# A change to a kernel

A Trainium2 kernel in Tile. Each change is traced through the code before it is run; then its result is given, and at the end why.

## The inputs

From the reference program:

~~~python
D_MODEL = 2048
BATCH = 1
SEQ = 256
DEPTH = 1
MIX_WIDTH = D_MODEL
POOL_WIDTH = MIX_WIDTH // 2
POOL_WINDOWS = (2, 4, 8, 16)
POOL_GROUP = POOL_WIDTH // len(POOL_WINDOWS)
ATTN_WIDTH = MIX_WIDTH - POOL_WIDTH
HEAD_DIM = 128
N_HEADS = ATTN_WIDTH // HEAD_DIM
DILATED_PATTERNS = ((128, 1), (512, 4), (2048, 16))
MAX_WINDOW = max(w for w, _ in DILATED_PATTERNS)
Q_BLOCK = 128
IN_WIDTH = POOL_WIDTH + 3 * ATTN_WIDTH
D_FF = 4 * D_MODEL
NORM_EPS = 1e-6
N_MEM = 256
D_MIX = D_MODEL
D_DELTA = D_MIX // 2
D_CONV = D_MIX - D_DELTA
DN_HEADS = 8
DN_HEAD_DIM = D_DELTA // DN_HEADS
DN_CONV_W = 4
DN_CHUNK = 64
CF_CONV_W = 31
XA_HEADS = 4
XA_HEAD_DIM = D_MODEL // XA_HEADS
D_FF_2 = 4 * D_MODEL
EPS = 1e-6
D_IN = 4 * D_DELTA + 2 * DN_HEADS + 2 * D_CONV
_drawn_inputs = setup_inputs
def setup_inputs(seed=0):
    out = dict(first_inputs(seed))
    for name, value in second_inputs(seed + 1).items():
        if name != "x":
            out[name + "_2"] = value
    return out
def setup_inputs(seed=0):
    import zlib
    import numpy as np
    out = dict(_drawn_inputs(seed))
    spreads = {}
    factors = {'norm_mix_g_2': 3.596,
     'dn_norm_g_2': 8.0,
     'cf_dw_b_2': 3.221,
     'cf_ln_g_2': 20.3,
     'cf_ln_b_2': 23.556,
     'norm_xa_g_2': 8.0,
     'norm_mem_g_2': 8.0,
     'norm_mlp_g_2': 12.62,
     'norm_final_g_2': 22.649}
    for name, (base, spread) in spreads.items():
        noise = np.random.default_rng([zlib.crc32(name.encode()), seed]).standard_normal(out[name].shape)
        drawn = base * np.exp(spread * noise) if base else spread * noise
        out[name] = __import__('jax').numpy.asarray(drawn.astype(out[name].dtype))
    for name, factor in factors.items():
        out[name] = (out[name] * factor).astype(out[name].dtype)
    return out
~~~

## The kernel

This version passes the check below. Parts that the changes do not touch are left out, as marked.

~~~python
import math
from contextlib import ExitStack
import numpy as np
import concourse.bacc as bacc
import concourse.bass as bass
import concourse.tile as tile
from concourse import mybir
from concourse.bass_utils import run_bass_kernel_spmd
F32 = mybir.dt.float32
F32R = mybir.dt.float32r
I32 = mybir.dt.int32
AF = mybir.ActivationFunctionType
ALU = mybir.AluOpType
AX = mybir.AxisListType
D = 2048
T = 256
KT = D // 128
EPS = 1e-6
HEADS = 8
WINDOWS = (2, 4, 8, 16)
# ... lines 21 to 26 stand in the diff
    ("g_fin", 16), ("g_mix2", 16), ("g_dn", 1), ("cf_b", 8), ("ln_g", 8), ("ln_b", 8),
    ("g_xa", 16), ("g_mem", 16), ("g_mlp2", 16), ("g_fin2", 16),
    ("dn_w", 96), ("cf_w", 248), ("a_log", 8), ("dt_bias", 8),
# ... lines 30 to 36 left out
CON_COLS = [
    ("ident", 128), ("dist", 384), ("logc", 384), ("tri", 128), ("mid", 128),
    ("after", 128), ("causal", 128), ("winv", 16),
# ... lines 40 to 46 left out
def shape_constants():
    p = np.arange(128)
    c = np.zeros((128, NCON), np.float32)
    def put(name, v):
        o, w = CON_OFF[name]
        c[:, o:o + w] = v
# ... lines 53 to 66 left out
def build(ctx, tc, a):
    nc = tc.nc
    PSUM = bass.MemoryType.PSUM
    cp = ctx.enter_context(tc.tile_pool(name="cp", bufs=1))
    wp = ctx.enter_context(tc.tile_pool(name="wp", bufs=3))
    p2 = ctx.enter_context(tc.tile_pool(name="p2", bufs=50))
    tp = ctx.enter_context(tc.tile_pool(name="tp", bufs=3))
    mm = ctx.enter_context(tc.tile_pool(name="mm", bufs=4, space=PSUM))
    sm = ctx.enter_context(tc.tile_pool(name="sm", bufs=4, space=PSUM))
    dp = ctx.enter_context(tc.tile_pool(name="dp", bufs=1, space=bass.MemoryType.DRAM))
    X = cp.tile([128, KT, T], F32, name="X")
    vec = cp.tile([128, NVEC], F32, name="vec")
    con = cp.tile([128, NCON], F32, name="con")
    ones = cp.tile([128, 1], F32, name="ones")
    avg = cp.tile([128, 128], F32, name="avg")
    def V(name, i=None, n=1):
        o, w = VEC_OFF[name]
        if i is None:
            return vec[:, o:o + w]
        return vec[:, o + i:o + i + n]
    def C(name):
        o, w = CON_OFF[name]
        return con[:, o:o + w]
    ident = C("ident")
    def big(dt=F32, name="b"):
        return p2.tile([128, 512], dt, name=name, tag="p2")
    class Packed:
        def __init__(self, n, name):
            self.t = [big(F32, name) for _ in range((n + 1) // 2)]
# ... lines 96 to 102 stand in the diff
        return tp.tile([128, w], F32, name=tag, tag=f"{tag}{w}", bufs=bufs)
    def psum(name="ps"):
        return sm.tile([128, 512], F32, name=name, tag="sm")
    def mul(out, x, y, eng=None):
        (eng or nc.vector).tensor_mul(out, x, y)
    def add(out, x, y, eng=None):
        (eng or nc.vector).tensor_add(out, x, y)
    def stt(out, x, s, y, op0, op1):
        nc.vector.scalar_tensor_tensor(out=out, in0=x, scalar=s, in1=y, op0=op0, op1=op1)
    def wload(src):
        raw = wp.tile([128, 1024], F32, name="raw", tag="raw", bufs=5)
        nc.sync.dma_start(out=raw, in_=src)
        hi = wp.tile([128, 1024], F32R, name="wH", tag="wH", bufs=3)
        nc.scalar.copy(hi, raw)
        lo = wp.tile([128, 1024], F32R, name="wL", tag="wL", bufs=3)
        nc.vector.tensor_sub(lo, raw, hi.bitcast(F32))
        return hi, lo
    def split(src, scale=None, name="a"):
        t = big(F32R, name)
        if scale is None:
            nc.scalar.copy(t[:, :256], src)
            nc.vector.tensor_sub(t[:, 256:], src, t[:, :256].bitcast(F32))
        else:
            nc.scalar.activation(t[:, :256], src, AF.Copy, scale=scale)
            stt(t[:, 256:], src, scale, t[:, :256].bitcast(F32), ALU.mult, ALU.subtract)
        return t
    def halves(ps, p=128):
        c = tmp("c")
        nc.scalar.copy(c[:p], ps[:p, 256:])
# ... lines 132 to 137 stand in the diff
            ps = {f: mm.tile([128, 512], F32, name="mm", tag="mm") for f in group}
            for kg in range(nkg):
                for f in group:
                    hi, lo = wload(W(f, kg))
                    for k in range(8):
                        x = at[kg * 8 + k]
                        first = kg == 0 and k == 0
                        last = kg == nkg - 1 and k == 7
                        w = slice(k * 128, k * 128 + 128)
                        nc.tensor.matmul(ps[f], lhsT=hi[:, w], rhs=x, start=first, stop=False)
                        nc.tensor.matmul(ps[f][:, :256], lhsT=lo[:, w], rhs=x[:, :256],
# ... lines 149 to 154 stand in the diff
            for kg in range(8):
                hi, lo = wload(W(n, kg))
                for k in range(2):
                    x = at[kg * 2 + k]
                    first = kg == 0 and k == 0
                    last = kg == 7 and k == 1
                    w = slice(k * 512, k * 512 + 512)
                    for t in range(2):
                        xh = x[:, t * 128:t * 128 + 128]
                        xl = x[:, 256 + t * 128:256 + t * 128 + 128]
# ... lines 165 to 172 stand in the diff
        nc.vector.tensor_scalar(out=ri, in0=v.bitcast(I32), scalar1=1, scalar2=None,
                                op0=ALU.logical_shift_right)
        nc.vector.tensor_scalar(out=ri, in0=ri, scalar1=-1, scalar2=RSQRT_SEED,
                                op0=ALU.mult, op1=ALU.add)
        h = tiny(w, "h")
        nc.vector.tensor_scalar(out=h, in0=v, scalar1=-0.5, scalar2=None, op0=ALU.mult)
        t = tiny(w, "t")
        for _ in range(3):
            mul(t, r, r)
            mul(t, t, h)
            stt(r, t, 1.5, r, ALU.add, ALU.mult)
        return r
    class Stat:
        def __init__(self):
            self.acc = long("acc")
            self.n = 0
        def add_sq(self, src, scale=1.0):
            if self.n == 0:
                nc.scalar.activation(self.acc, src, AF.Square, scale=scale)
            else:
                q = tmp("sq")
                nc.scalar.activation(q, src, AF.Square, scale=scale)
                add(self.acc, self.acc, q, nc.gpsimd)
            self.n += 1
        def mean(self, n, eps=EPS):
            ps = psum()
            for t in range(2):
                nc.tensor.matmul(ps[:, t:t + 1], lhsT=self.acc[:, t * 128:t * 128 + 128], rhs=ones,
                                 start=True, stop=True)
            v = tiny(2, "v")
            nc.vector.tensor_scalar(out=v, in0=ps[:, :2], scalar1=1.0 / n, scalar2=eps,
                                    op0=ALU.mult, op1=ALU.add)
            return v
        def rstd(self, n):
            return rsqrt(self.mean(n), 2)
    def bcast(r):
        ps = psum()
        for t in range(2):
            nc.tensor.matmul(ps[:, t * 128:t * 128 + 128], lhsT=r[:, t:t + 1].to_broadcast([128, 128]),
                             rhs=ident, start=True, stop=True)
        b = long("rb")
        nc.scalar.copy(b, ps[:, :256])
        return b
# ... lines 216 to 226 left out
    at = [in_stage(k, V("g_mix", k), st) for k in range(KT)]
    r1 = st.rstd(D)
    r1b = bcast(r1)
# ... lines 230 to 235 left out
    def evac_u(f, ps):
# ... lines 237 to 255 left out
        if f % 2 == 1:
            for o in range(2):
# ... lines 258 to 262 left out
                nc.scalar.activation(yp[i], po[:, :256], AF.Copy, scale=V("pool_scale", i))
                stp.add_sq(yp[i])
            dcur.clear()
    gemm_f(lambda f, kg: a["w_in_f"][f, kg], [[f] for f in range(8)], at, evac_u)
    vt = [[None, None], [None, None]]
    def evac_v(n, t, ps):
        vt[t][n] = big(F32, "v")
        nc.scalar.activation(vt[t][n], ps, AF.Copy, scale=r1[:, t:t + 1])
    gemm_t(lambda n, kg: a["w_in_t"][n, kg], range(2), at, evac_v)
    ymix = [None] * 16
    def norm_out(raw, gname, st, base):
        rb = bcast(st.rstd(1024))
        for i in range(8):
            y = tmp("t")
            stt(y, raw[i], V(gname, i), rb, ALU.mult, ALU.mult)
            ymix[base + i] = split(y)
    norm_out(yp, "g_pool", stp, 0)
# ... lines 280 to 285 stand in the diff
        stt(t, C("dist"), -SLOPES[h], C("logc"), ALU.mult, ALU.add)
        ps = psum()
        nc.tensor.matmul(ps[:, :128], lhsT=q[:, :128], rhs=k[:, :128], start=True, stop=True)
        nc.tensor.matmul(ps[:, 128:384], lhsT=q[:, 128:], rhs=k, start=True, stop=True)
        stt(t, ps[:, :384], 128.0 ** -0.5, t, ALU.mult, ALU.add)
        m = tiny(2, "m")
        nc.vector.reduce_max(m[:, 0:1], t[:, :128], axis=AX.X)
        nc.vector.reduce_max(m[:, 1:2], t[:, 128:], axis=AX.X)
        nm = tiny(2, "nm")
        nc.vector.tensor_scalar(out=nm, in0=m, scalar1=-1.0, scalar2=None, op0=ALU.mult)
        p = big(F32, "ap")[:, :384]
        l = tiny(2, "l")
        nc.scalar.activation(p[:, :128], t[:, :128], AF.Exp, bias=nm[:, 0:1], accum_out=l[:, 0:1])
        nc.scalar.activation(p[:, 128:], t[:, 128:], AF.Exp, bias=nm[:, 1:2], accum_out=l[:, 1:2])
# ... lines 300 to 310 stand in the diff
        nc.tensor.matmul(po[:, 128:256], lhsT=vt[1][h // 4][:, c], rhs=pts[:, 256:], start=False, stop=True)
        nc.scalar.copy(ya[h], po[:, :256])
        sta.add_sq(ya[h])
    def evac_qk(f, ps):
        h, is_k = f % 8, f >= 16
        s = halves(ps)
        if not is_k:
            qk[h] = big(F32, "qk")
# ... lines 319 to 327 stand in the diff
    def residual(gain, rb=None, after=None):
        st = Stat()
        nxt = [None] * KT
        def evac(f, ps):
            s = halves(ps)
            if rb is not None:
                mul(s, s, rb)
            add(X[:, f, :], X[:, f, :], s)
            if gain is not None:
                nxt[f] = split(X[:, f, :], gain(f))
            st.add_sq(X[:, f, :])
            if after is not None:
                after(f)
        return evac, nxt, st
    ev, at, st = residual(lambda f: V("g_mlp", f))
    gemm_f(lambda f, kg: a["w_out_f"][f, kg], SPLIT4, ymix, ev)
    def mlp(w1, w2, at, st, gain, after=None):
        r = st.rstd(D)
        rr = tiny(2, "rr")
        mul(rr, r, r)
# ... lines 348 to 367 left out
    mul(gg, V("g_fin"), V("g_mix2"))
    stg = Stat()
    at, st = mlp("w_up_f", "w_down_f", at, st, lambda f: gg[:, f:f + 1],
                 lambda f: stg.add_sq(X[:, f, :], V("g_fin", f)))
    r1 = st.rstd(D)
    m2 = stg.mean(D, 0.0)
    v2 = tiny(2, "v2")
    mul(v2, r1, r1)
    mul(v2, v2, m2)
    nc.vector.tensor_scalar(out=v2, in0=v2, scalar1=EPS, scalar2=None, op0=ALU.add)
    r2 = rsqrt(v2, 2)
    mul(r2, r2, r1)
    r1b = bcast(r1)
    cb = bcast(r2)
    half_w = cp.tile([128, 345], F32, name="half_w")
    o = VEC_OFF["dn_w"][0]
    nc.vector.tensor_scalar(out=half_w[:, :344], in0=vec[:, o:o + 344], scalar1=0.5, scalar2=None,
                            op0=ALU.mult)
    nc.vector.tensor_scalar(out=half_w[:, 344:345], in0=V("g_dn"), scalar1=0.5, scalar2=None,
                            op0=ALU.mult)
# ... lines 388 to 412 stand in the diff
        return x.rearrange("p (t h) -> p t h", t=2)
    def ts(out, x, s1, s2, o0, o1=None):
        if o1 is None:
# ... lines 416 to 516 stand in the diff
            nc.tensor.matmul(sc[:, t * 256:t * 256 + 256], lhsT=kq[h][:, t * 128:t * 128 + 128],
# ... lines 518 to 526 stand in the diff
        x = tmp("xc")
        mul(x, s, cb, nc.gpsimd)
        yv = tmp("yc")
        nc.scalar.activation(yv, x, AF.Copy, scale=half_w[:, f * 4 + 3:f * 4 + 4])
        for j in range(1, 4):
            stt(yv[:, j:], x[:, :256 - j], half_w[:, f * 4 + 3 - j:f * 4 + 4 - j], yv[:, j:],
                ALU.mult, ALU.add)
        th = tmp("th")
        nc.scalar.activation(th, yv, AF.Tanh)
        if kind == 0:
            kq[h] = big(F32, "kq")
            out = kq[h][:, 256:]
# ... lines 539 to 559 stand in the diff
                nc.scalar.dma_start(
                    out=db[i, b * 4:b * 4 + 4].rearrange("u s c -> s u c"),
                    in_=MT[b].rearrange("p (u c) -> p u c", u=4)[32 * i:32 * i + 32, :, 32 * i:32 * i + 32])
        tb = wp.tile([64, 1024], F32, name="tb", tag="raw", bufs=5)
        nc.scalar.dma_start(out=tb, in_=db.rearrange("i u s c -> (i u) (s c)"))
        xb = wp.tile([64, 1024], F32, name="xb", tag="raw", bufs=5)
        nc.gpsimd.memset(xb, 0.0)
# ... lines 567 to 605 stand in the diff
                                     start=True, stop=True)
# ... lines 607 to 623 stand in the diff
                                 rhs=xt[64:128, u, 64:128], start=True, stop=True)
# ... lines 625 to 661 stand in the diff
        F = rsqrt(so, 2)
# ... lines 663 to 676 stand in the diff
        mul(x, s, cb, nc.gpsimd)
# ... lines 678 to 725 stand in the diff
    def evac_vm(n, t, ps):
# ... lines 727 to 756 stand in the diff
    sx = tiny(2, "sx")
    ts(sx, rx, 512.0 ** -0.5, None, ALU.mult)
# ... lines 759 to 764 stand in the diff
        for t in range(2):
            ps = psum()
            for j in range(4):
                nc.tensor.matmul(ps[:, :256], lhsT=qx[4 * h + j][:, t * 128:t * 128 + 128], rhs=km[4 * h + j],
                                 start=j == 0, stop=j == 3)
            m = tiny(1, "xm")
            nc.vector.reduce_max(m, ps[:, :256], axis=AX.X)
            mul(m, m, nsx[:, t:t + 1])
            l = tiny(1, "xl")
            pt_ = p[:, t * 256:t * 256 + 256]
# ... lines 775 to 780 stand in the diff
                nc.tensor.transpose(pp[:, m_ * 256 + t * 128:m_ * 256 + t * 128 + 128],
# ... lines 782 to 787 stand in the diff
                nc.tensor.matmul(po[:, :256], lhsT=vm[m_][h][:, j * 128:j * 128 + 128],
                                 rhs=pT[:, m_ * 256:m_ * 256 + 256], start=m_ == 0, stop=m_ == 1)
            xo[4 * h + j] = split(po[:, :256])
    def evac_q(f, ps):
        c = tmp("c")
        nc.scalar.copy(c, ps[:, 256:])
        if f % 2 == 0:
            qx[f] = big(F32, "qx")
            qx[f + 1] = qx[f][:, 256:]
# ... lines 797 to 804 stand in the diff
    rb = bcast(st.rstd(D))
    for f in range(16):
        o = tmp("t")
        stt(o, X[:, f, :], V("g_fin2", f), rb, ALU.mult, ALU.mult)
# ... lines 809 to 822 left out
def arrange(i):
# ... lines 824 to 839 left out
    return {
        "xT": feat(i["x"][0]),
        "memT": feat(i["mem_2"][0]).reshape(128, KT * T),
        "vec": np.ascontiguousarray(np.concatenate([parts[n] for n, _ in VEC_COLS], axis=1)),
# ... lines 844 to 850 left out
        "w_ba": np.ascontiguousarray(
            w_in2[:, 4096:4112].reshape(KT, 128, 16).transpose(1, 0, 2)).reshape(128, 256),
# ... lines 853 to 858 left out
def kernel(**inputs):
    arrays = arrange(inputs)
    nc = bacc.Bacc("TRN2", target_bir_lowering=False, num_devices=1)
# ... lines 862 to 868 stand in the diff
    o = r.results[0]["out"]
    return np.ascontiguousarray(o.transpose(1, 0, 2).reshape(D, T).T).reshape(1, T, D)
~~~

## The check

Each version is built for the chip and then run in the instruction-level simulator with its race detector on. The run must end, and the outputs must be finite and agree with the reference within bounds. A version can fail by a data race, a semaphore race, a deadlock, NaN or inf, wrong values, a read of memory that it has not written, or a refusal by the build. The simulator fills memory that was never written with NaN and refuses most reads of bytes that still belong to an earlier tile. Tile gives a tile its slot at its first write; tiles of one tag take their slots in the order in which the code first writes them, while other ready work may be reordered; a deadlock over slots is found when the kernel is built.

## Change 1, to the kernel above

~~~diff
--- before.py
+++ after.py
@@ -21,6 +21,7 @@
 PATTERNS = ((128, 1), (512, 4), (2048, 16))
 SLOPES = [2.0 ** (-8.0 * (h + 1) / HEADS) for h in range(HEADS)]
 NEG = -1.0e30
+NT = 14
 RSQRT_SEED = 0x5F3759DF
 VEC_COLS = [
     ("g_mix", 16), ("pool_scale", 8), ("g_pool", 8), ("g_attn", 8), ("g_mlp", 16),
@@ -96,7 +97,7 @@
         def __getitem__(self, i):
             return self.t[i // 2][:, (i % 2) * 256:(i % 2) * 256 + 256]
     def tmp(name="t", w=256, dt=F32):
-        return tp.tile([128, w], dt, name=name, tag="t", bufs=20)
+        return tp.tile([128, w], dt, name=name, tag="t", bufs=NT)
     def long(name):
         return tp.tile([128, 256], F32, name=name, tag="long", bufs=8)
     def tiny(w, tag="y", bufs=8):
@@ -132,6 +133,25 @@
         s = tmp("s")
         add(s[:p], ps[:p, :256], c[:p])
         return s
+    class Queue:
+        def __init__(self, width):
+            self.width, self.todo, self.active = width, [], []
+        def put(self, task):
+            self.todo.append(task)
+        def step(self):
+            while self.todo and len(self.active) < self.width:
+                self.active.append(self.todo.pop(0))
+            for g in list(self.active):
+                if next(g, STOP) is STOP:
+                    self.active.remove(g)
+        def drain(self):
+            while self.todo or self.active:
+                self.step()
+    STOP = object()
+    queues = []
+    def pump():
+        for q in queues:
+            q.step()
     def gemm_f(W, groups, at, evac):
         nkg = len(at) // 8
         for group in groups:
@@ -149,6 +169,7 @@
                                          start=False, stop=last)
             for f in group:
                 evac(f, ps[f])
+                pump()
     def gemm_t(W, ns, at, evac):
         for n in ns:
             ps = [mm.tile([128, 512], F32, name="mt", tag="mm") for _ in range(2)]
@@ -165,8 +186,11 @@
                         nc.tensor.matmul(ps[t], lhsT=xh, rhs=hi[:, w], start=first, stop=False)
                         nc.tensor.matmul(ps[t], lhsT=xh, rhs=lo[:, w], start=False, stop=False)
                         nc.tensor.matmul(ps[t], lhsT=xl, rhs=hi[:, w], start=False, stop=last)
+                if kg % 2 == 1 and kg < 7:
+                    pump()
             for t in range(2):
                 evac(n, t, ps[t])
+            pump()
     def rsqrt(v, w):
         r = tiny(w, "r")
         ri = r.bitcast(I32)
@@ -280,6 +304,8 @@
     qk = {}
     ya = Packed(8, "ya")
     sta = Stat()
+    attn_q = Queue(2)
+    queues.append(attn_q)
     def attention(h):
         q, k = qk[h][:, :256], qk[h][:, 256:]
         t = big(F32, "at")[:, :384]
@@ -300,11 +326,13 @@
         nc.vector.reciprocal(l, l)
         nc.scalar.activation(p[:, :128], p[:, :128], AF.Copy, scale=l[:, 0:1])
         nc.scalar.activation(p[:, 128:], p[:, 128:], AF.Copy, scale=l[:, 1:2])
+        yield
         pt = psum()
         for j in range(3):
             nc.tensor.transpose(pt[:, j * 128:j * 128 + 128], p[:, j * 128:j * 128 + 128], ident)
         pts = big(F32, "apt")[:, :384]
         nc.vector.tensor_copy(pts, pt[:, :384])
+        yield
         c = slice((h % 4) * 128, (h % 4) * 128 + 128)
         po = psum()
         nc.tensor.matmul(po[:, :256], lhsT=vt[0][h // 4][:, c], rhs=pts[:, :256], start=True, stop=False)
@@ -319,9 +347,10 @@
         o = 256 if is_k else 0
         mul(qk[h][:, o:o + 256], s, r1b)
         if is_k:
-            attention(h)
+            attn_q.put(attention(h))
     order = [[f] for h in range(8) for f in (8 + h, 16 + h)]
     gemm_f(lambda f, kg: a["w_in_f"][f, kg], order, at, evac_qk)
+    attn_q.drain()
     norm_out(ya, "g_attn", sta, 8)
     SPLIT4 = [[0, 1, 2, 3]] + [[f] for f in range(4, 16)]
     ALLF = [[f] for f in range(16)]
@@ -388,25 +417,6 @@
     hln = cp.tile([128, 16], F32, name="hln")
     o = VEC_OFF["ln_g"][0]
     nc.vector.tensor_scalar(out=hln, in0=vec[:, o:o + 16], scalar1=0.5, scalar2=None, op0=ALU.mult)
-    wba = tmp("wba")
-    nc.sync.dma_start(out=wba, in_=a["w_ba"])
-    wbaH = tmp("wbaH", dt=F32R)
-    nc.scalar.copy(wbaH, wba)
-    wbaL = tmp("wbaL", dt=F32R)
-    nc.vector.tensor_sub(wbaL, wba, wbaH.bitcast(F32))
-    ps = mm.tile([128, 512], F32, name="mba", tag="mm")
-    for k in range(KT):
-        w = slice(k * 16, k * 16 + 16)
-        nc.tensor.matmul(ps[:16], lhsT=wbaH[:, w], rhs=at[k], start=k == 0, stop=False)
-        nc.tensor.matmul(ps[:16, :256], lhsT=wbaL[:, w], rhs=at[k][:, :256], start=False, stop=k == KT - 1)
-    s = halves(ps, 16)
-    baT = tmp("t")
-    mul(baT[:16], s[:16], cb[:16])
-    ps = psum()
-    for t in range(2):
-        nc.tensor.transpose(ps[:, t * 16:t * 16 + 16], baT[:16, t * 128:t * 128 + 128], ident[:16, :16])
-    ba = cp.tile([128, 2, 16], F32, name="ba")
-    nc.vector.tensor_copy(ba, ps[:, :32].rearrange("p (t c) -> p t c", t=2))
     def keep(name, w=16):
         return cp.tile([128, w], F32, name=name)
     def v28(x):
@@ -416,101 +426,115 @@
             nc.vector.tensor_scalar(out=out, in0=x, scalar1=s1, scalar2=None, op0=o0)
         else:
             nc.vector.tensor_scalar(out=out, in0=x, scalar1=s1, scalar2=s2, op0=o0, op1=o1)
-    beta = keep("beta")
-    nc.scalar.activation(v28(beta), ba[:, :, 0:8], AF.Tanh, scale=0.5)
-    ts(beta, beta, 0.5, 0.5, ALU.mult, ALU.add)
-    y = keep("y")
-    for t in range(2):
-        add(y[:, t * 8:t * 8 + 8], ba[:, t, 8:16], V("dt_bias"))
-    e = keep("e")
-    nc.scalar.activation(e, y, AF.Abs)
-    nc.scalar.activation(e, e, AF.Exp, scale=-1.0)
-    z = keep("z")
-    ts(z, e, 2.0, None, ALU.add)
-    nc.vector.reciprocal(z, z)
-    mul(z, z, e)
-    z2 = keep("z2")
-    mul(z2, z, z)
-    pl = keep("pl")
-    ts(pl, z2, 1.0 / 17.0, 1.0 / 15.0, ALU.mult, ALU.add)
-    for n in (13, 11, 9, 7, 5, 3, 1):
-        mul(pl, pl, z2)
-        ts(pl, pl, 1.0 / n, None, ALU.add)
-    mul(pl, pl, z)
-    ts(y, y, 0.0, None, ALU.max)
-    stt(y, pl, 2.0, y, ALU.mult, ALU.add)
-    ea = keep("ea", 8)
-    nc.scalar.activation(ea, V("a_log"), AF.Exp)
-    gl = keep("gl")
-    for t in range(2):
-        stt(gl[:, t * 8:t * 8 + 8], y[:, t * 8:t * 8 + 8], -1.0, ea, ALU.mult, ALU.mult)
-    ps = psum()
-    nc.tensor.matmul(ps[:, 0:16], lhsT=C("mid"), rhs=gl, start=True, stop=True)
-    nc.tensor.matmul(ps[:, 16:32], lhsT=C("tri"), rhs=gl, start=True, stop=True)
-    nc.tensor.matmul(ps[:, 32:48], lhsT=C("after"), rhs=gl, start=True, stop=True)
-    gmid = keep("gmid")
-    nc.vector.tensor_copy(gmid, ps[:, 0:16])
-    eg = keep("eg", 32)
-    nc.scalar.activation(eg, ps[:, 16:48], AF.Exp)
+    wba = tmp("wba")
+    nc.sync.dma_start(out=wba, in_=a["w_ba"])
+    wb = big(F32R, "wb").rearrange("p (k c) -> p k c", k=KT)
+    w3 = wba.rearrange("p (k c) -> p k c", k=KT)
+    nc.scalar.copy(wb[:, :, 0:16], w3)
+    nc.vector.tensor_sub(wb[:, :, 16:32], w3, wb[:, :, 0:16].bitcast(F32))
+    ps = mm.tile([128, 512], F32, name="mba", tag="mm")
+    for k in range(KT):
+        nc.tensor.matmul(ps[:16], lhsT=wb[:, k, 0:16], rhs=at[k], start=k == 0, stop=False)
+        nc.tensor.matmul(ps[:16, :256], lhsT=wb[:, k, 16:32], rhs=at[k][:, :256], start=False,
+                         stop=k == KT - 1)
+    s = halves(ps, 16)
+    baT = tmp("t")
+    mul(baT[:16], s[:16], cb[:16])
+    beta, gmid, eg = keep("beta"), keep("gmid"), keep("eg", 32)
     Dt = [big(F32, "Dt") for _ in range(4)]
-    for b in range(4):
+    def gates():
         ps = psum()
-        for j in range(4):
-            u = b * 4 + j
-            nc.tensor.matmul(ps[:, j * 128:j * 128 + 128],
-                             lhsT=gmid[:, u:u + 1].to_broadcast([128, 128]), rhs=ident,
-                             start=True, stop=True)
-        for j in range(4):
-            u = b * 4 + j
-            c = slice(j * 128, j * 128 + 128)
-            stt(Dt[b][:, c], ps[:, c], gmid[:, u:u + 1], C("causal"), ALU.subtract, ALU.add)
-        nc.scalar.activation(Dt[b], Dt[b], AF.Exp)
-    kq = {}
-    vT = Packed(8, "vT")
-    vtok = {}
-    rqk = keep("rqk", 32)
+        for t in range(2):
+            nc.tensor.transpose(ps[:, t * 16:t * 16 + 16], baT[:16, t * 128:t * 128 + 128], ident[:16, :16])
+        ba = keep("ba", 32)
+        nc.vector.tensor_copy(ba, ps[:, :32])
+        b3 = ba.rearrange("p (t c) -> p t c", t=2)
+        nc.scalar.activation(v28(beta), b3[:, :, 0:8], AF.Tanh, scale=0.5)
+        ts(beta, beta, 0.5, 0.5, ALU.mult, ALU.add)
+        y, e, z, z2, pl, gl = (keep(n) for n in ("y", "e", "z", "z2", "pl", "gl"))
+        for t in range(2):
+            add(y[:, t * 8:t * 8 + 8], b3[:, t, 8:16], V("dt_bias"))
+        nc.scalar.activation(e, y, AF.Abs)
+        nc.scalar.activation(e, e, AF.Exp, scale=-1.0)
+        ts(z, e, 2.0, None, ALU.add)
+        nc.vector.reciprocal(z, z)
+        mul(z, z, e)
+        mul(z2, z, z)
+        ts(pl, z2, 1.0 / 17.0, 1.0 / 15.0, ALU.mult, ALU.add)
+        for n in (13, 11, 9, 7, 5, 3, 1):
+            mul(pl, pl, z2)
+            ts(pl, pl, 1.0 / n, None, ALU.add)
+        mul(pl, pl, z)
+        ts(y, y, 0.0, None, ALU.max)
+        stt(y, pl, 2.0, y, ALU.mult, ALU.add)
+        ea = keep("ea", 8)
+        nc.scalar.activation(ea, V("a_log"), AF.Exp)
+        for t in range(2):
+            stt(gl[:, t * 8:t * 8 + 8], y[:, t * 8:t * 8 + 8], -1.0, ea, ALU.mult, ALU.mult)
+        yield
+        ps = psum()
+        nc.tensor.matmul(ps[:, 0:16], lhsT=C("mid"), rhs=gl, start=True, stop=True)
+        nc.tensor.matmul(ps[:, 16:32], lhsT=C("tri"), rhs=gl, start=True, stop=True)
+        nc.tensor.matmul(ps[:, 32:48], lhsT=C("after"), rhs=gl, start=True, stop=True)
+        nc.vector.tensor_copy(gmid, ps[:, 0:16])
+        nc.scalar.activation(eg, ps[:, 16:48], AF.Exp)
+        for b in range(4):
+            yield
+            ps = psum()
+            for j in range(4):
+                u = b * 4 + j
+                nc.tensor.matmul(ps[:, j * 128:j * 128 + 128],
+                                 lhsT=gmid[:, u:u + 1].to_broadcast([128, 128]), rhs=ident,
+                                 start=True, stop=True)
+            for j in range(4):
+                u = b * 4 + j
+                c = slice(j * 128, j * 128 + 128)
+                stt(Dt[b][:, c], ps[:, c], gmid[:, u:u + 1], C("causal"), ALU.subtract, ALU.add)
+            nc.scalar.activation(Dt[b], Dt[b], AF.Exp)
+    delta_q = Queue(3)
+    queues.append(delta_q)
+    delta_q.put(gates())
+    def rescale():
+        for f in range(16):
+            stt(X[:, f, :], X[:, f, :], V("g_fin", f), r1b, ALU.mult, ALU.mult)
+            if f % 2:
+                yield
+    kq, vT = {}, {}
     MT = [big(F32, "MT") for _ in range(4)]
     AT = [big(F32, "AT") for _ in range(4)]
     kd = [big(F32, "kd") for _ in range(2)]
-    bk = keep("bk")
-    bk2 = keep("bk2")
-    nk = keep("nk")
-    kds = keep("kds", 8)
     vtk = [big(F32, "vtk") for _ in range(4)]
+    hs = [keep("hs") for _ in range(8)]
     def U(tiles, u):
         return tiles[u // 4][:, (u % 4) * 128:(u % 4) * 128 + 128]
     def unit(h, t):
         return t * 8 + h
     def prep(h):
+        pv = psum()
+        for t in range(2):
+            nc.tensor.transpose(pv[:, t * 128:t * 128 + 128], vT[h][:, t * 128:t * 128 + 128], ident)
         ps = psum()
-        for j in range(2):
-            for t in range(2):
-                nc.tensor.transpose(ps[:, j * 256 + t * 128:j * 256 + t * 128 + 128],
-                                    kq[h][:, j * 256 + t * 128:j * 256 + t * 128 + 128], ident)
+        for j in range(4):
+            nc.tensor.transpose(ps[:, j * 128:j * 128 + 128], kq[h][:, j * 128:j * 128 + 128], ident)
         ss = tiny(4, "ss")
-        for j in range(2):
-            for t in range(2):
-                q = tmp("sqt", 128)
-                nc.scalar.activation(q, ps[:, j * 256 + t * 128:j * 256 + t * 128 + 128], AF.Square,
-                                     accum_out=ss[:, j * 2 + t:j * 2 + t + 1])
+        for j in range(4):
+            q = tmp("sqt", 128)
+            nc.scalar.activation(q, ps[:, j * 128:j * 128 + 128], AF.Square, accum_out=ss[:, j:j + 1])
         ts(ss, ss, EPS, None, ALU.add)
         r = rsqrt(ss, 4)
-        nc.vector.tensor_copy(rqk.rearrange("p (j t h) -> p j t h", j=2, t=2)[:, :, :, h],
-                              r.rearrange("p (j t) -> p j t", j=2))
-        rk = r[:, 0:2]
-        hb = v28(beta)[:, :, h]
-        hbk, hbk2, hnk = v28(bk)[:, :, h], v28(bk2)[:, :, h], v28(nk)[:, :, h]
-        mul(hbk, hb, rk)
-        mul(hbk2, hbk, rk)
-        mul(hnk, ss[:, 0:2], rk)
-        mul(kds[:, h:h + 1], rk[:, 0:1], eg[:, 16 + h:17 + h])
-        nc.scalar.activation(U(kd, h), ps[:, 0:128], AF.Copy, scale=kds[:, h:h + 1])
-        pv = psum()
-        for t in range(2):
-            nc.tensor.transpose(pv[:, t * 128:t * 128 + 128], vT[h][:, t * 128:t * 128 + 128], ident)
-        for t in range(2):
-            u = unit(h, t)
-            nc.scalar.activation(U(vtk, u), pv[:, t * 128:t * 128 + 128], AF.Copy, scale=nk[:, u:u + 1])
+        H = hs[h]
+        nc.vector.tensor_copy(H[:, 0:4], r)
+        mul(H[:, 4:6], v28(beta)[:, :, h], r[:, 0:2])
+        mul(H[:, 6:8], H[:, 4:6], r[:, 0:2])
+        mul(H[:, 8:10], ss[:, 0:2], r[:, 0:2])
+        mul(H[:, 10:11], r[:, 0:1], eg[:, 16 + h:17 + h])
+        ts(H[:, 11:12], eg[:, 8 + h:9 + h], -1.0, None, ALU.mult)
+        ts(H[:, 12:14], r[:, 2:4], 128.0 ** -0.5, None, ALU.mult)
+        nc.scalar.activation(U(kd, h), ps[:, 0:128], AF.Copy, scale=H[:, 10:11])
+        for t in range(2):
+            nc.scalar.activation(U(vtk, unit(h, t)), pv[:, t * 128:t * 128 + 128], AF.Copy,
+                                 scale=H[:, 8 + t:9 + t])
+        yield
         sc = psum()
         view = kq[h].rearrange("p (j c) -> p j c", j=2)
         for t in range(2):
@@ -518,9 +542,8 @@
                              rhs=view[:, :, t * 128:t * 128 + 128], start=True, stop=True)
         for t in range(2):
             u = unit(h, t)
-            stt(U(MT, u), sc[:, t * 256:t * 256 + 128], bk2[:, u:u + 1], U(Dt, u), ALU.mult, ALU.mult)
-            stt(U(AT, u), sc[:, t * 256 + 128:t * 256 + 256], rqk[:, u:u + 1], U(Dt, u),
-                ALU.mult, ALU.mult)
+            stt(U(MT, u), sc[:, t * 256:t * 256 + 128], H[:, 6 + t:7 + t], U(Dt, u), ALU.mult, ALU.mult)
+            stt(U(AT, u), sc[:, t * 256 + 128:t * 256 + 256], H[:, t:t + 1], U(Dt, u), ALU.mult, ALU.mult)
     def evac_qkv(f, ps):
         kind, h = f // 8, f % 8
         s = halves(ps)
@@ -539,21 +562,19 @@
         elif kind == 1:
             out = kq[h][:, :256]
         else:
-            out = vT[h]
+            out = vT[h] = tp.tile([128, 256], F32, name="vT", tag="vT", bufs=3)
         stt(out, th, 1.0, yv, ALU.add, ALU.mult)
         if kind == 2:
-            prep(h)
+            delta_q.put(prep(h))
     gemm_f(lambda f, kg: a["w_qkvz_f"][f, kg], [[j * 8 + h] for h in range(8) for j in range(3)],
            at, evac_qkv)
-    for f in range(16):
-        stt(X[:, f, :], X[:, f, :], V("g_fin", f), r1b, ALU.mult, ALU.mult)
-    XA = [big(F32, "XA") for _ in range(4)]
+    XA = [big(F32, "XA") for _ in range(2)]
     XB = [big(F32, "XB") for _ in range(4)]
-    uu = [big(F32, "uu") for _ in range(4)]
+    ymix = [None] * 16
+    zs = Packed(8, "zs")
     def invert():
-        for i in range(4):
-            nc.gpsimd.memset(XA[i], 0.0)
-            nc.gpsimd.memset(XB[i], 0.0)
+        for x in XB:
+            nc.gpsimd.memset(x, 0.0)
         db = dp.tile([4, 16, 32, 32], F32, name="db")
         for i in range(4):
             for b in range(4):
@@ -567,39 +588,46 @@
         nc.gpsimd.memset(xb[:, 0:1024:33], 1.0)
         t3 = tb.rearrange("p (s c) -> p s c", s=32)
         x3 = xb.rearrange("p (c s) -> p c s", c=32)
+        yield
         for j in range(31):
             n = 31 - j
-            w = tp.tile([64, 256], F32, name="fs", tag="t", bufs=20)
+            w = tp.tile([64, 256], F32, name="fs", tag="t", bufs=NT)
             w3 = w[:, :n * (j + 1)].rearrange("p (i s) -> p i s", i=n)
             mul(w3, t3[:, j, j + 1:32].unsqueeze(2).to_broadcast([64, n, j + 1]),
                 x3[:, j, 0:j + 1].unsqueeze(1).to_broadcast([64, n, j + 1]))
             nc.vector.tensor_sub(x3[:, j + 1:32, 0:j + 1], x3[:, j + 1:32, 0:j + 1], w3)
+            if j % 8 == 7:
+                yield
         dx = dp.tile([4, 16, 32, 32], F32, name="dx")
         nc.scalar.dma_start(out=dx.rearrange("i u c s -> (i u) (c s)"), in_=xb)
+        xav = [x.rearrange("p (u s) -> p u s", u=8) for x in XA]
+        xbv = [x.rearrange("p (u s) -> p u s", u=4) for x in XB]
         for i in range(4):
+            o = (i % 2) * 32
+            for b in range(2):
+                nc.scalar.dma_start(out=xav[b][32 * i:32 * i + 32, :, o:o + 32],
+                                    in_=dx[i, b * 8:b * 8 + 8].rearrange("u c s -> c u s"))
+        for i in range(4):
+            o = (i % 2) * 32
             for b in range(4):
-                nc.scalar.dma_start(
-                    out=XA[b].rearrange("p (u s) -> p u s", u=4)[32 * i:32 * i + 32, :, 32 * i:32 * i + 32],
-                    in_=dx[i, b * 4:b * 4 + 4].rearrange("u c s -> c u s"))
+                nc.vector.transpose(xbv[b][32 * i:32 * i + 32, :, 32 * i:32 * i + 32],
+                                    xav[b // 2][32 * i:32 * i + 32, (b % 2) * 4:(b % 2) * 4 + 4, o:o + 32])
+        yield
         for b in range(4):
-            nc.vector.transpose(XB[b], XA[b])
-        for b in range(4):
-            v = lambda t: t.rearrange("p (u c) -> p u c", u=4)
-            mt, xa, xt = v(MT[b]), v(XA[b]), v(XB[b])
-            lo_, hi_ = (0, 64), (32, 96)
+            mt, xt = MT[b].rearrange("p (u c) -> p u c", u=4), xbv[b]
+            xa = xav[b // 2][:, (b % 2) * 4:(b % 2) * 4 + 4, :]
+            pairs = ((0, 32), (64, 96))
             p1 = psum()
-            for k in range(2):
-                l, g = lo_[k], hi_[k]
+            for l, g in pairs:
                 for u in range(4):
                     nc.tensor.matmul(p1[g:g + 32, u * 32:u * 32 + 32], lhsT=mt[l:l + 32, u, g:g + 32],
-                                     rhs=xa[l:l + 32, u, l:l + 32], start=True, stop=True)
+                                     rhs=xa[l:l + 32, u, 0:32], start=True, stop=True)
             P = tmp("ip")
-            for k in range(2):
-                g = hi_[k]
+            for l, g in pairs:
                 nc.scalar.copy(P[g:g + 32, :128], p1[g:g + 32, :128])
+            yield
             p2_ = psum()
-            for k in range(2):
-                l, g = lo_[k], hi_[k]
+            for l, g in pairs:
                 for u in range(4):
                     c = slice(u * 32, u * 32 + 32)
                     nc.tensor.matmul(p2_[g:g + 32, c], lhsT=xt[g:g + 32, u, g:g + 32], rhs=P[g:g + 32, c],
@@ -607,17 +635,18 @@
                     c2 = slice(128 + u * 32, 128 + u * 32 + 32)
                     nc.tensor.matmul(p2_[l:l + 32, c2], lhsT=P[g:g + 32, c], rhs=xt[g:g + 32, u, g:g + 32],
                                      start=True, stop=True)
-            for k in range(2):
-                l, g = lo_[k], hi_[k]
-                pv = p2_.rearrange("p (x u c) -> p x u c", x=4, u=4)
-                ts(xa[g:g + 32, :, l:l + 32], pv[g:g + 32, 0], -1.0, None, ALU.mult)
+            pv = p2_.rearrange("p (x u c) -> p x u c", x=4, u=4)
+            for l, g in pairs:
+                ts(xa[g:g + 32, :, 0:32], pv[g:g + 32, 0], -1.0, None, ALU.mult)
                 ts(xt[l:l + 32, :, g:g + 32], pv[l:l + 32, 1], -1.0, None, ALU.mult)
+            yield
             p3 = psum()
             for u in range(4):
                 nc.tensor.matmul(p3[64:128, u * 64:u * 64 + 64], lhsT=mt[0:64, u, 64:128],
                                  rhs=xa[0:64, u, 0:64], start=True, stop=True)
             P = tmp("ip")
             nc.scalar.copy(P[64:128], p3[64:128, :256])
+            yield
             p4 = psum()
             for u in range(4):
                 nc.tensor.matmul(p4[0:64, u * 64:u * 64 + 64], lhsT=P[64:128, u * 64:u * 64 + 64],
@@ -625,37 +654,38 @@
             ts(xt[0:64, :, 64:128], p4[0:64, :256].rearrange("p (u c) -> p u c", u=4), -1.0, None, ALU.mult)
     def chain(h):
         u0, u1 = unit(h, 0), unit(h, 1)
+        H = hs[h]
         ps = psum()
         nc.tensor.matmul(ps[:, :128], lhsT=U(XB, u0), rhs=U(vtk, u0), start=True, stop=True)
-        ts(U(uu, u0), ps[:, :128], bk[:, u0:u0 + 1], None, ALU.mult)
+        W = big(F32, "W")
+        U0, S, ot = W[:, 0:128], W[:, 128:256], W[:, 256:512]
+        R, U1 = U0, S
+        nc.scalar.activation(U0, ps[:, :128], AF.Copy, scale=H[:, 4:5])
+        yield
         s1 = psum()
-        nc.tensor.matmul(s1[:, :128], lhsT=U(kd, h), rhs=U(uu, u0), start=True, stop=True)
-        S = tmp("S", 128)
-        nc.scalar.copy(S, s1[:, :128])
-        o = psum()
-        nc.tensor.matmul(o[:, :128], lhsT=U(AT, u0), rhs=U(uu, u0), start=True, stop=True)
+        nc.tensor.matmul(s1[:, :128], lhsT=U(kd, h), rhs=U0, start=True, stop=True)
+        nc.tensor.matmul(s1[:, 128:256], lhsT=U(AT, u0), rhs=U0, start=True, stop=True)
+        nc.vector.tensor_copy(S, s1[:, :128])
+        nc.scalar.copy(ot[:, :128], s1[:, 128:256])
+        yield
         zq = psum()
         nc.tensor.matmul(zq[:, :128], lhsT=kq[h][:, 128:256], rhs=S, start=True, stop=True)
         nc.tensor.matmul(zq[:, 128:256], lhsT=kq[h][:, 384:512], rhs=S, start=True, stop=True)
-        neg = tiny(1, "neg")
-        ts(neg, eg[:, u1:u1 + 1], -1.0, None, ALU.mult)
-        R = tmp("R", 128)
-        stt(R, zq[:, :128], neg, U(vtk, u1), ALU.mult, ALU.add)
-        oq = tmp("oq", 128)
-        nc.scalar.activation(oq, zq[:, 128:256], AF.Copy, scale=eg[:, u1:u1 + 1])
+        stt(R, zq[:, :128], H[:, 11:12], U(vtk, u1), ALU.mult, ALU.add)
+        nc.scalar.activation(ot[:, 128:], zq[:, 128:256], AF.Copy, scale=eg[:, u1:u1 + 1])
+        yield
         ps = psum()
         nc.tensor.matmul(ps[:, :128], lhsT=U(XB, u1), rhs=R, start=True, stop=True)
-        ts(U(uu, u1), ps[:, :128], bk[:, u1:u1 + 1], None, ALU.mult)
-        nc.tensor.matmul(o[:, 128:256], lhsT=U(AT, u1), rhs=U(uu, u1), start=True, stop=True)
-        ot = tmp("ot", 256)
-        nc.scalar.copy(ot[:, :128], o[:, :128])
-        add(ot[:, 128:], o[:, 128:256], oq)
+        nc.scalar.activation(U1, ps[:, :128], AF.Copy, scale=H[:, 5:6])
+        yield
+        o = psum()
+        nc.tensor.matmul(o[:, :128], lhsT=U(AT, u1), rhs=U1, start=True, stop=True)
+        add(ot[:, 128:], o[:, :128], ot[:, 128:])
         so = tiny(2, "so")
         for t in range(2):
             q = tmp("sqt", 128)
             nc.scalar.activation(q, ot[:, t * 128:t * 128 + 128], AF.Square, accum_out=so[:, t:t + 1])
-        rq = tiny(2, "rq")
-        ts(rq, rqk.rearrange("p (j t h) -> p j t h", j=2, t=2)[:, 1, :, h], 128.0 ** -0.5, None, ALU.mult)
+        rq = H[:, 12:14]
         mul(so, so, rq)
         mul(so, so, rq)
         ts(so, so, 1.0 / 128.0, EPS, ALU.mult, ALU.add)
@@ -663,14 +693,13 @@
         mul(F, F, rq)
         for t in range(2):
             ts(ot[:, t * 128:t * 128 + 128], ot[:, t * 128:t * 128 + 128], F[:, t:t + 1], None, ALU.mult)
+        yield
         pt = psum()
         for t in range(2):
             nc.tensor.transpose(pt[:, t * 128:t * 128 + 128], ot[:, t * 128:t * 128 + 128], ident)
         yo = tmp("t")
         stt(yo, pt[:, :256], half_w[:, 344:345], zs[h], ALU.mult, ALU.mult)
         ymix[h] = split(yo)
-    ymix = [None] * 16
-    zs = Packed(8, "zs")
     def evac_z(f, ps):
         s = halves(ps)
         x = tmp("xc")
@@ -678,48 +707,99 @@
         th = tmp("th")
         nc.scalar.activation(th, x, AF.Tanh, scale=0.5)
         stt(zs[f - 24], th, 1.0, x, ALU.add, ALU.mult)
-    invert()
+    delta_q.drain()
+    delta_q.width = 1
+    delta_q.put(invert())
     gemm_f(lambda f, kg: a["w_qkvz_f"][f, kg], [[f] for f in range(24, 32)], at, evac_z)
-    for h in range(8):
-        chain(h)
-    cy = Packed(8, "cy")
-    cc = {}
+    gemm_at = at
+    cy, cin = Packed(8, "cy"), Packed(8, "cin")
     lsum = long("lsum")
-    def conv(i, x):
-        yv = cy[i]
-        w = lambda j: half_w[:, 96 + i * 31 + j:96 + i * 31 + j + 1]
-        nc.scalar.activation(yv, x, AF.Identity, scale=w(30), bias=V("cf_b", i))
-        for sft in range(1, 31):
-            stt(yv[:, sft:], x[:, :256 - sft], w(30 - sft), yv[:, sft:], ALU.mult, ALU.add)
+    stl = Stat()
+    conv_q = Queue(1)
+    queues.append(conv_q)
+    def conv(i):
+        x, y = cin[i], cy[i]
+        w = lambda j: half_w[:, 96 + i * 31 + 30 - j:96 + i * 31 + 30 - j + 1]
+        nc.scalar.activation(y, x, AF.Identity, scale=w(0), bias=V("cf_b", i))
+        z = tp.tile([128, 256], F32, name="cz", tag="cz", bufs=2)
+        nc.gpsimd.memset(z[:, :1], 0.0)
+        nc.scalar.activation(z[:, 1:], x[:, :255], AF.Copy, scale=w(1))
+        k = 2
+        for step in range(10):
+            if step < 9:
+                p = tmp("cp")
+                nc.scalar.activation(p[:, k:], x[:, :256 - k], AF.Copy, scale=w(k))
+                add(z[:, k:], z[:, k:], p[:, k:], nc.gpsimd)
+                k += 1
+            for _ in range(2):
+                stt(y[:, k:], x[:, :256 - k], w(k), y[:, k:], ALU.mult, ALU.add)
+                k += 1
+            if step % 2:
+                yield
+        assert k == 31
+        add(y, y, z)
         if i == 0:
-            nc.gpsimd.tensor_copy(lsum, yv)
+            nc.gpsimd.tensor_copy(lsum, y)
         else:
-            add(lsum, lsum, yv, nc.gpsimd)
+            add(lsum, lsum, y, nc.gpsimd)
+    def layer_norm():
+        ps = psum()
+        nc.tensor.matmul(ps[:, :256], lhsT=avg, rhs=lsum, start=True, stop=True)
+        mu = long("mu")
+        nc.scalar.copy(mu, ps[:, :256])
+        for i in range(8):
+            nc.vector.tensor_sub(cy[i], cy[i], mu)
+            stl.add_sq(cy[i])
+            if i % 2:
+                yield
+        yield
+        lb = bcast(stl.rstd(1024))
+        for i in range(8):
+            yv = tmp("yc")
+            mul(yv, cy[i], lb)
+            w = tmp("xc")
+            nc.scalar.activation(w, yv, AF.Identity, scale=hln[:, i:i + 1], bias=hln[:, 8 + i:9 + i])
+            th = tmp("th")
+            nc.scalar.activation(th, w, AF.Tanh)
+            q = tmp("t")
+            stt(q, th, 1.0, w, ALU.add, ALU.mult)
+            ymix[8 + i] = split(q)
+            if i % 2:
+                yield
     def evac_glu(f, ps):
         i = f % 8
         s = halves(ps)
         if f < 8:
-            x = tmp("xg")
-            mul(x, s, cb)
-            cc[i] = x
+            mul(cin[i], s, cb)
             return
         x = tmp("xc")
         mul(x, s, cb, nc.gpsimd)
         th = tmp("th")
         nc.scalar.activation(th, x, AF.Tanh, scale=0.5)
-        c = tmp("cin")
-        stt(c, th, 1.0, cc[i], ALU.add, ALU.mult)
-        conv(i, c)
+        stt(cin[i], th, 1.0, cin[i], ALU.add, ALU.mult)
+        conv_q.put(conv(i))
+    mt = [None] * 16
+    stm = Stat()
+    def mem_prep():
+        for c in range(4):
+            raw = wp.tile([128, 1024], F32, name="raw", tag="raw", bufs=5)
+            nc.sync.dma_start(out=raw, in_=a["memT"][:, c * 1024:c * 1024 + 1024])
+            for j in range(4):
+                src = raw[:, j * 256:j * 256 + 256]
+                mt[c * 4 + j] = split(src, V("g_mem", c * 4 + j))
+                stm.add_sq(src)
+                if j % 2:
+                    yield
+    delta_q.drain()
+    delta_q.width = 4
+    for h in range(8):
+        delta_q.put(chain(h))
+    conv_q.put(rescale())
+    delta_q.put(mem_prep())
     gemm_f(lambda f, kg: a["w_glu_f"][f, kg], [[f] for i in range(8) for f in (i, 8 + i)], at, evac_glu)
-    mt = []
-    stm = Stat()
-    for c in range(4):
-        raw = wp.tile([128, 1024], F32, name="raw", tag="raw", bufs=5)
-        nc.sync.dma_start(out=raw, in_=a["memT"][:, c * 1024:c * 1024 + 1024])
-        for j in range(4):
-            src = raw[:, j * 256:j * 256 + 256]
-            mt.append(split(src, V("g_mem", c * 4 + j)))
-            stm.add_sq(src)
+    delta_q.drain()
+    conv_q.put(layer_norm())
+    conv_q.width = 2
     rm = stm.rstd(D)
     rmb = bcast(rm)
     vm = [[None] * 4 for _ in range(2)]
@@ -727,30 +807,12 @@
         vm[t][n] = big(F32, "vm")
         nc.scalar.activation(vm[t][n], ps, AF.Copy, scale=rm[:, t:t + 1])
     gemm_t(lambda n, kg: a["xa_wv_t"][n, kg], range(4), mt, evac_vm)
-    ps = psum()
-    nc.tensor.matmul(ps[:, :256], lhsT=avg, rhs=lsum, start=True, stop=True)
-    mu = long("mu")
-    nc.scalar.copy(mu, ps[:, :256])
-    stl = Stat()
-    for i in range(8):
-        nc.vector.tensor_sub(cy[i], cy[i], mu)
-        stl.add_sq(cy[i])
-    lb = bcast(stl.rstd(1024))
-    for i in range(8):
-        yv = tmp("yc")
-        mul(yv, cy[i], lb)
-        w = tmp("xc")
-        nc.scalar.activation(w, yv, AF.Identity, scale=hln[:, i:i + 1], bias=hln[:, 8 + i:9 + i])
-        th = tmp("th")
-        nc.scalar.activation(th, w, AF.Tanh)
-        q = tmp("t")
-        stt(q, th, 1.0, w, ALU.add, ALU.mult)
-        ymix[8 + i] = split(q)
     km = Packed(16, "km")
     def evac_km(f, ps):
         s = halves(ps)
         mul(km[f], s, rmb)
     gemm_f(lambda f, kg: a["xa_wk_f"][f, kg], ALLF, mt, evac_km)
+    conv_q.drain()
     ev, at, st = residual(lambda f: V("g_xa", f))
     gemm_f(lambda f, kg: a["w_out2_f"][f, kg], SPLIT4, ymix, ev)
     rx = st.rstd(D)
@@ -759,6 +821,8 @@
     nsx = tiny(2, "nsx")
     ts(nsx, sx, -1.0, None, ALU.mult)
     qx = {}
+    xa_q = Queue(2)
+    queues.append(xa_q)
     xo = [None] * 16
     def xattn(h):
         p = big(F32, "xp")
@@ -775,6 +839,7 @@
             nc.scalar.activation(pt_, ps[:, :256], AF.Exp, scale=sx[:, t:t + 1], bias=m, accum_out=l)
             nc.vector.reciprocal(l, l)
             ts(pt_, pt_, l, None, ALU.mult)
+            yield
         pp = psum()
         for t in range(2):
             for m_ in range(2):
@@ -782,6 +847,7 @@
                                     p[:, t * 256 + m_ * 128:t * 256 + m_ * 128 + 128], ident)
         pT = big(F32, "xpT")
         nc.vector.tensor_copy(pT, pp)
+        yield
         for j in range(4):
             po = psum()
             for m_ in range(2):
@@ -797,8 +863,9 @@
             qx[f] = qx[f][:, :256]
         add(qx[f], ps[:, :256], c)
         if f % 4 == 3:
-            xattn(f // 4)
+            xa_q.put(xattn(f // 4))
     gemm_f(lambda f, kg: a["xa_wq_f"][f, kg], ALLF, at, evac_q)
+    xa_q.drain()
     ev, at, st = residual(lambda f: V("g_mlp2", f))
     gemm_f(lambda f, kg: a["xa_wo_f"][f, kg], SPLIT4, xo, ev)
     _, st = mlp("mlp1_f", "mlp2_f", at, st, None)
@@ -862,7 +929,7 @@
     aps = {n: nc.dram_tensor(n, v.shape, mybir.dt.from_np(v.dtype), kind="ExternalInput").ap()
            for n, v in arrays.items()}
     aps["out"] = nc.dram_tensor("out", (128, KT, T), F32, kind="ExternalOutput").ap()
-    with tile.TileContext(nc) as tc:
+    with tile.TileContext(nc, schedule_with_timeline_sim=True) as tc:
         with ExitStack() as ctx:
             build(ctx, tc, aps)
     r = run_bass_kernel_spmd(nc, [arrays], core_ids=[0])
~~~

### Trace

1. Hunks in diff order.
 - `NT = 14`: tag `t` falls from 20 slots to 14.
 - `Queue`, `pump`: generators are stepped after each `evac` and inside `gemm_t`.
 - `attention` becomes a generator (2 yields, width 2).
 - The beta/decay code moves into `gates()`; `wb` is one p2 tile; `Dt` has four p2 tiles.
 - `prep` becomes a generator with `hs[h]` columns; `vT` gets its own tag with 3 slots.
 - `XA` shrinks to two tiles viewed as u=8, s=64; its memset is gone; `XB` is filled by 32x32 vector transposes.
 - `chain` uses one p2 tile `W`; conv, layer norm, memory prep and `xattn` become queued tasks; `cin` and tag `cz` are new; the scheduler uses a timeline simulation.

2. PSUM across yields. `mm` has 4 banks and `sm` has 4, together 8. In `attention`, `pt` is copied into `pts` before the second yield. In `invert`, `p1` is copied to `P` before its yield, and `p2_`, `p3`, `p4` are consumed in the step that fills them. In `chain`, `s1`, `zq` and `o` are likewise consumed at once. No `sm` tile is held over a yield, so interleaving tasks does not pin banks.

3. Attention order. `[[f] for h ... (8+h, 16+h)]` puts `attention(h)` at the second evac of each head. It needs 3 steps (scores, transpose, values), one per pump, with width 2. `qk[h]` is fully written before the put, and `vt` comes from an earlier gemm. `attn_q.drain()` precedes `norm_out(ya, ...)`. Closed.

4. `gates()` by hand. Part 1 ends at the `yield` after `gl`. Part 2 writes `gmid` and `eg` and stops at the yield of b=0. Part 3 writes `Dt[0]`, part 4 `Dt[1]`, part 5 `Dt[2]`, part 6 `Dt[3]`. It is put before the qkv gemm, and nothing steps it earlier. `gemm_f` pumps once per single-f group, so parts 1..6 fall in pumps 1..6.

5. Does `prep(0)` see these writes? The gemm order for h=0 is f=0, 8, 16. At f=16 (`kind == 2`) `vT[0]` is written and `delta_q.put(prep(0))` runs, so pump 3 runs gates part 3 and then prep(0) part 1. Part 1 reads `v28(beta)` (part 1), and `eg[:, 16:17]` and `eg[:, 8:9]` (part 2). These are in order.

6. Pump 4 (after f=1) runs gates part 4, which writes `Dt[1]`, then prep(0) part 2: `stt(U(MT, u), ..., U(Dt, u), ...)` for `u = unit(h, t)`, meaning u=0 and u=8. `U(Dt, 8)` is `Dt[8 // 4]` = `Dt[2]`, columns 0:128. Its first write is `stt(Dt[b][:, c], ...)` with b=2 in gates part 5, at pump 5. So the code reads `Dt[2]` before anything has written it. `big()` writes nothing, and a tile gets its slot only at its first write. Tracked dependencies follow code order, so no reordering makes the later write serve this read.

7. Is that only one head? prep(1) part 1 runs at pump 6 and part 2 at pump 7, after `Dt[3]`. So the fault hits head 0, t=1 alone, but both `MT` and `AT` of unit 8 take it, on every schedule.

8. `vT` slots: prep(h) part 1 consumes `vT[h]` in the pump of its put, so three slots rotate without a wait on later code. Active tasks are at most gates plus one prep. Closed.

9. `XA` coverage. The DMAs write `xav[b][32*i:32*i+32, :, o:o+32]` with `o = (i % 2) * 32`: i=0 fills partitions 0..31, s 0:32; i=1 fills 32..63, s 32:64; i=2 fills 64..95, s 0:32; i=3 fills 96..127, s 32:64. The later `ts(xa[g:g+32, :, 0:32], ...)` adds partitions 32..63 and 96..127, s 0:32. Then `p3` takes `rhs=xa[0:64, u, 0:64]`. Who writes partitions 0..31, s 32:64? The old zeros came from `nc.gpsimd.memset(XA[i], 0.0)`, and the new loop is `for x in XB`. Those bytes have no writer. The matmul streams all 64 rows of the contraction, so output columns 32:64 of each unit take in unwritten or leftover p2 bytes. This is a second certain read of the same kind.

10. `XB`: memset to zero, diagonal blocks from `nc.vector.transpose` (32x32 blocks, input and output on the same partitions), and the upper blocks by `ts`. The pairing of `xt[g:g+32, u, g:g+32]` matches. Closed.

11. p2 slots (50). During the z gemm: `at` 16, `kq` 8, `MT` 4, `AT` 4, `kd` 2, `vtk` 4, `XA` 2, `XB` 4, `zs` 4 make 48, with `Dt` finished. In glu, `MT` and `XA` are done: 42 plus `cin` 1 and four `W` make 47. At its end `at` 16, `cin` 4, `cy` 4, `ymix` 8 and `mt` 8 make 40. It is tight, and no circular wait shows in these counts.

12. `W` reuse in `chain`: R overwrites U0 after `s1` has read it; U1 overwrites S after both `zq` matmuls. These are tracked accesses in code order, so they are closed. The `conv` taps: 9 steps use 1+2 each and the last uses 2, from k=2 to 31, and the assertion holds. `z[:, :1]` is zeroed and `z[:, 1:]` written before the adds. The GpSimd operands are all in SBUF.

13. Weighing. Step 6 is met first and is certain: `Dt[2]` is read before its first write. Step 9 is independent and also certain: the zero block of `XA` lost its memset. The slot counts leave a smaller chance of a deadlock at build. The forecast is a read of memory that was never written or still belongs to another tile.

Verdict before the run: it reads memory that it has not written, or goes out of bounds (chance of passing: 3 in 100).

### Result

The version deadlocked.

~~~text
DeadlockException: Deadlock detected!
Tile cz_14181 (needed by I-14182, InstMemset from kernel.py::725) is waiting for a slot of tag 'cz' (without tag= or offset=, a tile's tag is its name) of pool 'tp' (bufs=2); all of that tag's slots are held by cz_13479, cz_14042.
Tile hs_9948 (needed by I-10490, InstTensorScalarPtr from kernel.py::426) is waiting for a slot of tag 'hs' (without tag= or offset=, a tile's tag is its name) of pool 'cp' (bufs=1); all of that tag's slots are held by hs_9947.
Tile ps_10684 (needed by I-10685, InstMatmult from kernel.py::518) is waiting for a slot of tag 'sm' of pool 'sm' (bufs=4); all of that tag's slots are held by ps_10452, ps_10455, ps_10555, ps_10681.
Tile mm_11020 (needed by I-11027, InstMatmult from kernel.py::167) is waiting for a slot of tag 'mm' (without tag= or offset=, a tile's tag is its name) of pool 'mm' (bufs=4); all of that tag's slots are held by mm_10724, mm_10791, mm_10850, mm_10953.
Tile wH_11104 (needed by I-11105, InstTensorCopy from kernel.py::117) is waiting for a slot of tag 'wH' (without tag= or offset=, a tile's tag is its name) of pool 'wp' (bufs=3); all of that tag's slots are held by wH_11023, wH_11045, wH_11082.
Tile raw_11309 (needed by I-11310, InstDMACopy from kernel.py::115) is waiting for a slot of tag 'raw' (without tag= or offset=, a tile's tag is its name) of pool 'wp' (bufs=5); all of that tag's slots are held by raw_11102, raw_11183, raw_11205, raw_11250, raw_11272.
If the tiles on a line above must be live at the same time, raise bufs= for their tag or give some of them another tag.
  line 932, in kernel: with tile.TileContext(nc, schedule_with_timeline_sim=True) as tc:
~~~

## Trying a fix

`hs` is the root of the wait: `keep("hs")` runs eight times, all eight share one name and hence one tag in pool `cp`, bufs=1. hs_9947 is head 0's and lives until `chain(0)` reads `H[:, 12:14]`; hs_9948, head 1's, waits at I-10490, a `ts` on `H`. `chain(0)` comes after every `prep` and `invert`, which need heads 1 to 7. The sm, mm, wH, raw and cz lines follow from it. Eight names supply eight slots; other `keep` names occur once. Three faults behind it are mended too: steps 6 and 9 hold (`Dt[2]` order, `XA` zeros), and at width 2 `layer_norm` starts beside `conv(7)`, reading `lsum` and changing `cy[7]` too early.

~~~diff
--- before.py
+++ after.py
@@ -479,5 +479,5 @@
         nc.vector.tensor_copy(gmid, ps[:, 0:16])
         nc.scalar.activation(eg, ps[:, 16:48], AF.Exp)
-        for b in range(4):
+        for b in (0, 2, 1, 3):
             yield
             ps = psum()
@@ -505,5 +505,5 @@
     kd = [big(F32, "kd") for _ in range(2)]
     vtk = [big(F32, "vtk") for _ in range(4)]
-    hs = [keep("hs") for _ in range(8)]
+    hs = [keep(f"hs{h}") for h in range(8)]
     def U(tiles, u):
         return tiles[u // 4][:, (u % 4) * 128:(u % 4) * 128 + 128]
@@ -574,5 +574,5 @@
     zs = Packed(8, "zs")
     def invert():
-        for x in XB:
+        for x in XA + XB:
             nc.gpsimd.memset(x, 0.0)
         db = dp.tile([4, 16, 32, 32], F32, name="db")
@@ -744,4 +744,6 @@
             add(lsum, lsum, y, nc.gpsimd)
     def layer_norm():
+        while len(conv_q.active) > 1:
+            yield
         ps = psum()
         nc.tensor.matmul(ps[:, :256], lhsT=avg, rhs=lsum, start=True, stop=True)
~~~

Each head now keeps its own 64-byte row of scalars until its chain ends. `Dt[2]` is written in pump 4 just before `prep(0)` reads it, the memset restores the zero block, and `layer_norm` waits until `conv(7)` has left the queue. The p2 count peaks near 49 of 50 in the `km` gemm, which is tight but has no circular wait. Left-out lines and the three-dimensional transposes remain the risk. Chance of passing: 77 in 100.

The patched version passed the check.

The pass confirms that the slot wait is gone and that the four hunks together agree with the reference; it was not run on a chip. No run tested a hunk alone: the `hs` hunk removes the shared slot that the message names, and the other three rest on code readings. The guard in `layer_norm` takes away only an overlap that was the fault itself, since `mu` needs the `lsum` that `conv(7)` completes. The `XA` memset covers more than the one missing block needs.

## Why change 1 failed

Tiles of one tag that are live together need as many slots as there are tiles, and without `tag=` or `offset=` the name is the tag. The rule comes from the message; the count comes from the code. Before the change, the replaced code kept its per-head scalars in columns of separately named tiles such as `bk`, `bk2`, `nk` and `rqk`, one tile per name, so no two shared the single slot.

On a chip. The build stops while the instructions are being ordered, so no program exists and nothing reaches a chip.

The trace in hindsight. No step visited the slots of `hs`. Step 1 listed "`hs[h]` columns", and step 5 traced `prep` without asking where the tiles live. Step 11 counted only `p2`, and step 13 left a deadlock as a smaller chance on those counts. One count of step 11 is also wrong: when the glu gemm ends, `cy` has one tile written, not four, because `conv_q` at width 1 spends nine of the 16 pumps on `rescale` and six on `conv(0)`, and has only begun `conv(1)`. The printed code had the answer: `bufs=1` on `cp`, `keep` without a tag, one name eight times, and reads in both `prep` and `chain`.

Step 13 also called the `Dt[2]` read "met first". Slot deadlocks are found at build, before the simulator could report such a read. Recounted, steps 6 and 9 hold as code readings: unit 8 is read at pump 4 while its write falls at pump 5, and `XA` partitions 0 to 31, columns 32 to 63 of each unit have no writer. No run showed either alone, and the patched version has neither.

The trace also missed the early start of `layer_norm`: no step followed `conv_q` past the glu gemm. With one task queued behind `conv(7)` and a width of 2, the order in the queue does not make the later task wait for the earlier one to end. The patched version holds `layer_norm` until it is the only active task.

To carry over. When a change builds a list of tiles through a helper that takes its tag from the name, count the tiles alive together against the `bufs` of that tag (the pool's `bufs` where the `tile` call gives none), and follow the last use of a tile that holds a slot to see whether it depends on a later tile that waits for one. Do this before ranking faults that only a run could show.
